# A change to a kernel

A Trainium2 kernel in Tile. Each change is traced through the code before it is run; then its result is given, and at the end why.

## The inputs

From the reference program:

~~~python
D_MODEL = 1024
BATCH = 1
SEQ = 256
DEPTH = 2
N_META = 16
CHUNK = 128
PAD = CHUNK
ROPE_THETA = 10000.0
EPS = 1e-6
LB_FLOOR = 1e-30
RET_HEADS = 4
RET_DK = 128
RET_DV = 256
HG_HEADS = 8
HG_DK = 128
HG_DV = 128
DA_HEADS = 8
DA_DH = 64
DA_DV = 2 * DA_DH
N_BRANCH = 3
BRANCH_WIDTH = 1024
D_FF = 2816
CONV_W = 3
Q_BLOCK = 128
MASK_VALUE = -1e30
RET_QK_W = RET_HEADS * RET_DK
RET_V_W = RET_HEADS * RET_DV
HG_K_W = HG_HEADS * HG_DK
HG_V_W = HG_HEADS * HG_DV
DA_QK_W = DA_HEADS * 2 * DA_DH
DA_V_W = DA_HEADS * DA_DV
IN_SPLITS = (RET_QK_W, RET_QK_W, RET_V_W, RET_V_W, HG_K_W, HG_K_W, HG_V_W, HG_V_W, DA_QK_W, DA_QK_W, DA_V_W, N_BRANCH * D_MODEL)
IN_WIDTH = sum(IN_SPLITS)
F32 = jnp.float32
MLA_HEADS = 4
MLA_Q_RANK = 256
MLA_KV_RANK = 128
MLA_NOPE = 64
MLA_ROPE = 32
MLA_V = 64
CONV_WIDTH = 256
CONV_K = 3
DSA_HEADS = 4
DSA_HEAD_DIM = 64
IDX_HEADS = 8
IDX_DIM = 32
DSA_TOPK_MAX = 256
GLA_HEADS = 4
GLA_DK = 32
GLA_DV = 64
GLA_GATE_RANK = 16
GLA_TAU = 16.0
def setup_inputs(seed=0):
    out = dict(first_inputs(seed))
    for name, value in second_inputs(seed + 1).items():
        if name != "x":
            out[name + "_2"] = value
    return out
def setup_inputs(seed=0):
    import zlib
    import numpy as np
    out = dict(_drawn_inputs(seed))
    spreads = {}
    factors = {'mla_q_norm_g_2': 6.956, 'mla_kv_norm_g_2': 3.991, 'gla_b_gate_2': 2.868}
    for name, (base, spread) in spreads.items():
        noise = np.random.default_rng([zlib.crc32(name.encode()), seed]).standard_normal(out[name].shape)
        drawn = base * np.exp(spread * noise) if base else spread * noise
        out[name] = __import__('jax').numpy.asarray(drawn.astype(out[name].dtype))
    for name, factor in factors.items():
        out[name] = (out[name] * factor).astype(out[name].dtype)
    return out
~~~

## The kernel

This version passes the check below. Parts that the changes do not touch are left out, as marked.

~~~python
import math
from collections import deque
from contextlib import ExitStack
import numpy as np
import concourse.bass as bass
import concourse.tile as tile
from concourse import mybir
from concourse._compat import with_exitstack
F32 = mybir.dt.float32
F32R = mybir.dt.float32r
BF16 = mybir.dt.bfloat16
U8 = mybir.dt.uint8
# ... lines 13 to 16 left out
P = 128
D = 1024
KD = D // P
SEQ = 256
NM = 16
NT = NM + SEQ
DEPTH = 2
DFF = 2816
KF = DFF // P
EPS = 1e-6
# ... lines 27 to 29 left out
BR1 = (1, 2, 0)
# ... lines 31 to 40 left out
for _n, _w in (("cq", 256), ("ckv", 128), ("krope", 32), ("cb", 256), ("cc", 256), ("cx", 256),
               ("dq", 256), ("dk", 64), ("dv", 64), ("iq", 256), ("ik", 32), ("iw", 8),
               ("gq", 128), ("gk", 128), ("gv", 256), ("glr", 16), ("gr", 256), ("gate", 4096)):
# ... lines 44 to 46 left out
def shape_constants():
    f = np.float32
    t = np.arange(NT, dtype=f)
# ... lines 50 to 55 left out
    same = (q[:, None] // NM) == (q[None, :] // NM)
# ... lines 57 to 67 left out
    cols = np.stack([inv2, sg2, even, 1.0 - even], axis=1)
    c1 = np.concatenate([ident, caus, metam, cda, sda, cre, sre, cols], axis=1).astype(f)
# ... lines 70 to 77 left out
    qq = np.arange(SEQ)
    gap = qq[None, :] - k[:, None]
    d0 = np.where(gap[:, None, :] >= 0, np.exp(lg[None, :, None] * np.maximum(gap, 0)[:, None, :]), 0.0) * sc
    dm = np.zeros((P, 2, SEQ))
# ... lines 82 to 89 left out
VECS = (("nmix", "norm_mix_g"), ("nffn", "norm_ffn_g"), ("nfin", "norm_final_g"), ("lb", "hg_lb"),
        ("sub", "da_subln_g"), ("amix", "attn_norm_g_2"), ("affn", "ffn_norm_g_2"), ("afin", "final_norm_g_2"),
# ... lines 92 to 94 left out
for _n, _w in (("nmix", 16), ("nffn", 16), ("nfin", 8), ("lb", 16), ("sub", 2), ("amix", 16), ("affn", 16),
# ... lines 96 to 101 left out
def weight_plan():
    units, chunks = {}, []
    def unit(key, kind, w, nk, cols):
        nf = sum(c[1] for c in cols)
        step = max(1, CHUNK // nf)
        for k0 in range(0, nk, step):
            n = min(step, nk - k0)
            chunks.append((n, nf, [(c[2] if len(c) > 2 else w, k0, n, c[0], c[1]) for c in cols]))
        units.setdefault(key, []).append((kind, nk, nf, -(-nk // step)))
    def feats(key, w, nk, c0, nf, first_k=False):
        c = c0
        while c < c0 + nf:
            wd = 512 if first_k and c == c0 and nf >= 512 else 256
            unit(key, "k" if wd == 512 else "f", w, nk, [(c, wd)])
            c += wd
    for li in range(DEPTH):
        w = ("w_in", li)
        o = dict(rq=0, rk=512, rv=1024, rg=2048, hq=3072, hf=4096, hi=5120, hg=6144, dq=7168, dk=8192, dv=9216, mg=10240)
        for g in range(2):
            for i, nm in enumerate(("hf", "hq", "hi", "hg")):
                feats((li, nm, g), w, KD, o[nm] + 512 * g, 512, first_k=(g == 0 and i == 0))
        for g in range(2):
            for nm in ("dk", "dq", "dv"):
                feats((li, nm, g), w, KD, o[nm] + 512 * g, 512)
        for nm in ("rk", "rq"):
            feats((li, nm, 0), w, KD, o[nm], 512)
        for g in range(2):
            for nm in ("rv", "rg"):
                feats((li, nm, g), w, KD, o[nm] + 512 * g, 512)
        for i, br in enumerate(BR1):
            for b in BR1[i + (i > 0):i + 2]:
                feats((li, "mg", b), w, KD, o["mg"] + 1024 * b, 1024)
            feats((li, "wb", br), ("w_branch", li, br), KD, 0, 1024)
        for i in range(2):
            unit((li, "wo", i), "k", ("w_out", li), KD, [(512 * i, 512)])
        for j in range(KF // 2):
            wf = ("w_ffn_in", li)
            if j == 0:
                unit((li, "fi", j), "k", wf, KD, [(0, 256), (DFF, 256)])
            else:
# ... lines 142 to 145 left out
    for li in range(DEPTH):
        w = ("w_in_2", li)
        o = IN2
        unit((li, "2a"), "k", w, KD, [(o["iq"], 256), (o["cq"], 256)])
        unit((li, "2misc"), "f", w, KD, [(o["krope"], 32), (o["krope"] + 16, 16), (o["krope"], 16), (o["ik"], 40), (o["glr"], 24)])
        unit((li, "2b"), "f", w, KD, [(o["ckv"], 128), (o["dk"], 128)])
# ... lines 152 to 162 left out
        for i, br in enumerate(BR2):
            for b in BR2[i + (i > 0):i + 2]:
                feats((li, "2gate", b), w, KD, o["gate"] + 1024 * b, 1024)
            for c in (0, 512):
                unit((li, "2wb", br), "f", ("w_branch_2", li, br), 2, [(c, 512)])
# ... lines 168 to 179 left out
def lay_out(x):
# ... lines 181 to 183 left out
    for i, (nk, nf, srcs) in enumerate(chunks):
# ... lines 185 to 194 left out
    xt = xt.reshape(KD, P, NT).transpose(1, 0, 2).reshape(P, -1)
    out = {"ws": ws, "xv": np.concatenate(vec + [xt], axis=1), "cvw": conv.reshape(DEPTH, -1, P).transpose(2, 0, 1)}
    return {n: np.ascontiguousarray(v) for n, v in out.items()}
class Stream:
    def __init__(self, tc, src, chunks, raw_pool, hl_pool, raw_bufs, ahead):
        self.tc, self.nc = tc, tc.nc
        self.src, self.chunks = src, chunks
        self.raw_pool, self.hl_pool = raw_pool, hl_pool
        self.raw_bufs, self.ahead = raw_bufs, ahead
        self.raws, self.parts = {}, {}
        self.small = 4
        self.n_dma = self.n_split = self.n_get = 0
    def _dma(self):
# ... lines 208 to 210 left out
        raw = self.raw_pool.tile([P, BLOCK], F32, name="wraw", tag="wraw")
        for j, (nk, nf, _) in enumerate(self.chunks[i:i + 2]):
# ... lines 213 to 220 left out
    def _split(self):
# ... lines 222 to 227 left out
        raw = self.raws.pop(i)
        h = self.hl_pool.tile([P, nk, nf], F32R, name="wh", tag="wh")
        l = self.hl_pool.tile([P, nk, nf], F32R, name="wl", tag="wl")
        self.nc.scalar.activation(h, raw, AF.Copy)
        self.nc.vector.tensor_tensor(l, raw, h.bitcast(F32), ALU.subtract)
# ... lines 233 to 236 left out
    def get(self):
# ... lines 238 to 241 left out
        return self.parts.pop(i)
class Background:
    def __init__(self):
        self.lanes = [deque(), deque(), deque()]
        self.turn = 0
        self.credit = 0.0
    def add(self, g, lane=0, key=None):
# ... lines 249 to 268 left out
    def need(self, *keys):
        def left():
            return [l for l, q in enumerate(self.lanes) if any(k in keys for k, _ in q)]
# ... lines 272 to 275 left out
def kernel_body(ctx: ExitStack, tc: tile.TileContext, a: dict):
    nc = tc.nc
    V, S, T, G = nc.vector, nc.scalar, nc.tensor, nc.gpsimd
    PSUM = bass.MemoryType.PSUM
    const = ctx.enter_context(tc.tile_pool(name="const", bufs=1))
    rawp = ctx.enter_context(tc.tile_pool(name="rawp", bufs=RAWB))
# ... lines 282 to 288 stand in the diff
        return pools["act"].tile(list(shape), dt, name=name, tag="t1", bufs=pools["n1"])
    def sm(name, shape, dt=F32):
        return pools["act"].tile(list(shape), dt, name=name, tag="sm", bufs=24)
    def one(name, shape, dt=F32):
        return pools["act"].tile(list(shape), dt, name=name, tag=name, bufs=1)
    def psm(name, shape):
        return ps_mx.tile(list(shape), F32, name=name, tag="mx")
    tt, ts, stt = V.tensor_tensor, V.tensor_scalar, V.scalar_tensor_tensor
    b1 = ExitStack()
    pools["act"] = b1.enter_context(tc.tile_pool(name="act1", bufs=1))
    xv = const.tile([P, NVEC + KD * NT], F32, name="xv")
    vec, XR = xv[:, 0:NVEC], xv[:, NVEC:].rearrange("p (k t) -> p k t", t=NT)
    c1 = const.tile([P, 3 * P + 4 * NT + 4], F32, name="c1")
    cvw = const.tile([P, DEPTH, 4 * 2 * KF], F32, name="cvw")
    ident = c1[:, 0:P]
    o0 = 3 * P
    cda, sda = c1[:, o0:o0 + NT], c1[:, o0 + NT:o0 + 2 * NT]
    cre, sre = c1[:, o0 + 2 * NT:o0 + 3 * NT], c1[:, o0 + 3 * NT:o0 + 4 * NT]
    ccol = c1[:, o0 + 4 * NT:]
    lmask = const.tile([P, len(LEVELS), P], U8, name="lmask")
    ident_b = const.tile([P, P], BF16, name="ident_b")
    caus_b = const.tile([P, P], BF16, name="caus_b")
    metam_b = const.tile([P, P], BF16, name="metam_b")
# ... lines 312 to 319 stand in the diff
    units, chunks = weight_plan()
    st = Stream(tc, a["ws"], chunks, rawp, hlp, RAWB, AHEAD)
    bg = Background()
    def lin(key, xs, n, evac, nbg=1, each=None, mx=False):
        idx = 0
        for kind, nk, nf, nch in units[key]:
            nft = nf // P
            if kind == "k":
                pss = [ps_lin.tile([P, 512], F32, name="lin", tag="lin") for _ in range(nft)]
                k = 0
                for _ in range(nch):
                    h, l = st.get()
                    for kk in range(h.shape[1]):
                        xh, xl = xs(k)
                        for f in range(nft):
                            hf, lf = h[:, kk, f * P:(f + 1) * P], l[:, kk, f * P:(f + 1) * P]
                            T.matmul(pss[f][:, :n], hf, xh, start=(k == 0), stop=False)
                            T.matmul(pss[f][:, :n], lf, xh, start=False, stop=False)
                            T.matmul(pss[f][:, :n], hf, xl, start=False, stop=(k == nk - 1))
# ... lines 339 to 346 left out
            else:
                chs = [st.get() for _ in range(nch)]
                for f in range(nft):
                    ps = psm("linm", (P, 512)) if mx else ps_lin.tile([P, 512], F32, name="lin", tag="lin")
                    k = 0
                    for h, l in chs:
                        for kk in range(h.shape[1]):
                            xh, xl = xs(k)
                            hf, lf = h[:, kk, f * P:(f + 1) * P], l[:, kk, f * P:(f + 1) * P]
                            T.matmul(ps[:, :n], hf, xh, start=(k == 0), stop=False)
                            T.matmul(ps[:, :n], lf, xh, start=False, stop=False)
                            T.matmul(ps[:, :n], hf, xl, start=False, stop=(k == nk - 1))
# ... lines 359 to 369 left out
            S.preload_act_table_set(LNEXP)
    def sigmoid(pairs):
        act_batch([(o, i, AF.Sigmoid) for o, i in pairs])
    def silu(o, i, last):
        if last:
# ... lines 375 to 387 stand in the diff
    def split(h, l, x):
# ... lines 389 to 436 stand in the diff
        nc.sync.dma_start(xv[:, c:e], a["xv"][:, c:e])
        c = e
        if j < 4:
            st._dma()
# ... lines 441 to 444 left out
    lmf = t4("lmf", shape=(P, len(LEVELS), P))
# ... lines 446 to 448 left out
    for i, t in enumerate((ident_b, caus_b, metam_b)):
        V.tensor_copy(t, c1[:, i * P:(i + 1) * P])
    def rope_tile(out, ps, cR, sR, half, scale, q0=0):
        sw = t1("ropesw", shape=(P, NT - q0))
        out, cR, sR = out[:, q0:], cR[:, q0:], sR[:, q0:]
        for b in range(0, P, 2 * half):
            S.activation(sw[b:b + half], ps[b + half:b + 2 * half], AF.Copy, scale=scale)
            S.activation(sw[b + half:b + 2 * half], ps[b:b + half], AF.Copy, scale=scale)
        stt(out, ps, scale, cR, ALU.mult, ALU.mult)
        tt(sw, sw, sR, ALU.mult)
        tt(out, out, sw, ALU.add)
    def v_natural(vT, name):
        res = t4(name, shape=(P, 2, 4, P))
# ... lines 462 to 467 left out
    def mixer1(li, xp):
        q0 = NM - 2 if li + 1 == DEPTH else 0
        R = xp.R
        xp.normalize()
        S.preload_act_table_set(LNEXP)
        if li:
            h0, h1 = vcol("lb", 0, 8), vcol("lb", 8, 8)
# ... lines 475 to 477 left out
            for i, h in enumerate((h0, h1)):
                tt(lbt[:, i], h, m, ALU.subtract)
# ... lines 480 to 484 left out
            ts(lbt[:, 1], lbt[:, 1], LB_FLOOR, None, ALU.max)
        BH = {b: [None, None] for b in range(3)}
        BL = {b: [None, None] for b in range(3)}
        def new_branch(b, g):
            if BH[b][g] is None:
                BH[b][g] = t4(f"bh{b}{g}", F32R)
                BL[b][g] = t4(f"bl{b}{g}", F32R)
# ... lines 492 to 495 left out
        def hgrn(g, f, k, q, vT, gt):
            hs = range(4)
            m0 = 64 * g
            qf = t4("hqf")
            tt(qf, q, f, ALU.mult)
            at0 = t4("hat0", shape=(P, 4, SEQ))
            at1 = t1("hat1", shape=(P, 4, P))
            eb, ebt, o = {1: f}, t4("heb"), 0
            for s in (2, 4, 8, 16, 32, 64, 128):
                nb = (NT if s <= NM else SEQ) // s
                eb[s] = ebt.rearrange("p h t -> p (h t)")[:, o:o + 4 * nb].rearrange("p (h b) -> p h b", h=4)
                o += 4 * nb
# ... lines 508 to 519 left out
            def update(s):
# ... lines 521 to 523 left out
                nb = (NT - o) // (2 * s)
                for x, a0, c in ((k, 0, 1), (qf, s, 0)):
                    xv = x[:, :, o:].rearrange("p h (b c) -> p h b c", c=2 * s)[:, :, :, a0:a0 + s]
                    tt(xv, xv, ev[:, :, :, c:c + 1].to_broadcast([P, 4, nb, s]), ALU.mult)
# ... lines 528 to 579 left out
            for h in hs:
                r0 = m0 + 32 * (h // 2)
# ... lines 582 to 584 left out
            for hp in range(2):
                po = psm("hpo", (P, 2, 2, P))
                r0 = m0 + 32 * hp
# ... lines 588 to 598 left out
        def head_norm(po):
            p, n, w = po.shape
            sq, ms, u, r = t1("fsq", shape=(p, w)), sm("fms", (p, n)), sm("fu", (p, n)), sm("fr", (p, n))
# ... lines 602 to 612 left out
        def finish(dh, dl, x, sg=None, gcol=None):
            if gcol is None:
                o = t1("fg", shape=tuple(x.shape))
                tt(o, x, sg, ALU.mult)
                split(dh, dl, o)
            else:
                S.activation(dh, x, AF.Identity, scale=gcol)
                stt(dl, x, gcol, dh.bitcast(F32), ALU.mult, ALU.subtract)
# ... lines 621 to 692 left out
        def da(g, q, k, vT):
# ... lines 694 to 702 left out
            n0, n1 = NM + P, NT
            W = {}
            def soft(h):
# ... lines 706 to 711 left out
                sums = sm("dsum", (P, 2, 2))
                for m in range(2):
                    r0 = 64 * m
# ... lines 715 to 717 left out
                    T.matmul(ps[:, n0:], q[r0:r0 + 64, h, NM + P:], k[r0:r0 + 64, h, :], start=True, stop=False)
                    T.matmul(ps[:, n0 + n0:], ident_b, caus_b, start=False, stop=True)
                    for i, sl in enumerate((slice(0, n0), slice(n0, n0 + n1))):
                        V.tensor_reduce(nmx[:, m, i:i + 1], ps[:, sl], AX.X, ALU.max, negate=True)
                        S.activation(p[:, m, sl], ps[:, sl], AF.Exp, bias=nmx[:, m, i:i + 1], accum_out=sums[:, m, i:i + 1])
                V.reciprocal(sums, sums)
                ts(sums[:, 1], sums[:, 1], nlam[:, 0:1], None, ALU.mult)
                for i, sl in enumerate((slice(0, n0), slice(n0, n0 + n1))):
                    ts(w[:, j, sl], p[:, 0, sl], sums[:, 0, i:i + 1], None, ALU.mult)
                    stt(w[:, j, sl], p[:, 1, sl], sums[:, 1, i:i + 1], w[:, j, sl], ALU.mult, ALU.add)
            def flip(hp):
                w = W.pop(hp)
                r0 = 64 * g + 32 * hp
                pm = psm("dpm", (P, SEQ))
                wm = t1("dwm", shape=(P, 2, 2, NM))
                for i in range(2):
                    V.tensor_copy(wm[:, i], w[:, :, i * n0:i * n0 + NM])
                    T.matmul(pm[r0:r0 + 32, i * P:(i + 1) * P], wm[:, i].rearrange("p j t -> p (j t)"), ident,
                             start=True, stop=True)
                wtm = t1("dwtm", shape=(P, 2, SEQ))
                for j in range(2):
                    ts(wtm[r0:r0 + 32, j], pm[r0:r0 + 32], ccol[r0:r0 + 32, 2 + j:3 + j], None, ALU.mult)
# ... lines 740 to 749 left out
            def values(hp, wtm, wts):
                r0 = 64 * g + 32 * hp
                po = psm("dpo", (P, 2, 2, P))
                for j in range(2):
                    h, wt = 2 * hp + j, wts[j]
                    for i in range(2):
# ... lines 756 to 758 left out
                        T.matmul(po[:, i, j], wtm[r0:r0 + 32, j, i * P:(i + 1) * P], dvst[r0:r0 + 32], start=False, stop=True)
# ... lines 760 to 779 left out
        def da_meta():
            p = t1("dmp", shape=(P, 2, P))
            nmx, sums = sm("nmx", (P, 2)), sm("dsum", (P, 2))
            for m in range(2):
                r0 = 64 * m
                ps = psm("dps", (P, P))
                T.matmul(ps, dm["q"][r0:r0 + 64].rearrange("p h t -> p (h t)"),
                         dm["k"][r0:r0 + 64].rearrange("p h t -> p (h t)"), start=True, stop=False)
                T.matmul(ps, ident_b, metam_b, start=False, stop=True)
                V.tensor_reduce(nmx[:, m:m + 1], ps, AX.X, ALU.max, negate=True)
                S.activation(p[:, m], ps, AF.Exp, bias=nmx[:, m:m + 1], accum_out=sums[:, m:m + 1])
            V.reciprocal(sums, sums)
            ts(sums[:, 1:2], sums[:, 1:2], nlam[:, 0:1], None, ALU.mult)
            w = t1("dmw", shape=(P, P))
            ts(w, p[:, 0], sums[:, 0:1], None, ALU.mult)
            stt(w, p[:, 1], sums[:, 1:2], w, ALU.mult, ALU.add)
# ... lines 796 to 803 left out
        for g in range(2):
            q, k, vT = (t4(f"d{n}") for n in ("q", "k", "v"))
            lin((li, "dk", g), xp.xs, NT, lambda i, ps: rope_tile(k[:, i], ps, cda, sda, 32, 1.0), 2)
            if q0:
                G.memset(q[:, :, 0:q0], 0.0)
            lin((li, "dq", g), from_t(xp.xs, q0), NT - q0, lambda i, ps: rope_tile(q[:, i], ps, cda, sda, 32, 0.125, q0), 2)
            run_rows((li, "dv", g), vT, 2)
            bg.add(da(g, q, k, vT), 1, ("d", g))
        bg.add(da_meta(), 1, "dm")
        rq, rk = t4("rq"), t4("rk")
        lin((li, "rk", 0), xp.xs, NT, lambda i, ps: rope_tile(rk[:, i], ps, cre, sre, 64, 1.0), 2)
        if q0:
            G.memset(rq[:, :, 0:q0], 0.0)
        lin((li, "rq", 0), from_t(xp.xs, q0), NT - q0, lambda i, ps: rope_tile(rq[:, i], ps, cre, sre, 64, 1.0, q0), 2)
        rvst = one("rvst", [64, 2, P], F32)
        rsg = one("rsg", [P, 2, 4, NM], F32)
        def ret(g, vT, gt, rcd, rcm):
            vn = v_natural(vT, "rvn")
# ... lines 822 to 830 left out
            for j in range(2):
                V.tensor_copy(kmp[:, j, NM * j:NM * j + NM], rk[:, 2 * g + j, 0:NM])
            pm = psm("rpm", (P, 2, SEQ))
            r0 = 32 * g
            for j in range(2):
                T.matmul(pm[r0:r0 + 32, j], kmp[:, j], rq[:, 2 * g + j, NM:], start=True, stop=True)
            atm = t1("ratm", shape=(P, 2, SEQ))
            tt(atm[r0:r0 + 32], pm[r0:r0 + 32], rcm[r0:r0 + 32, 0:2 * SEQ].rearrange("p (a b) -> p a b", b=SEQ), ALU.mult)
            yield
            for j in range(2):
                h = 2 * g + j
                ps = psm("rps", (P, 3 * P))
                T.matmul(ps[:, 0:SEQ], rk[:, h, NM:NM + P], rq[:, h, NM:], start=True, stop=True)
                T.matmul(ps[:, SEQ:], rk[:, h, NM + P:], rq[:, h, NM + P:], start=True, stop=True)
                at = t1("rat", shape=(P, 3 * P))
                tt(at[:, 0:SEQ], ps[:, 0:SEQ], rcd[:, h], ALU.mult)
                tt(at[:, SEQ:], ps[:, SEQ:], rcd[:, h, 0:P], ALU.mult)
                yield
                po = psm("rpo", (P, 2, 2 * P))
                for i in range(2):
                    T.matmul(po[:, i], at[:, i * P:(i + 1) * P], vn[:, 0, 2 * j:2 * j + 2], start=True, stop=False)
                    if i:
                        T.matmul(po[:, i], at[:, SEQ:], vn[:, 1, 2 * j:2 * j + 2], start=False, stop=False)
                    T.matmul(po[:, i], atm[r0:r0 + 32, j, i * P:(i + 1) * P], rvst[r0:r0 + 32], start=False, stop=True)
# ... lines 855 to 858 left out
        def ret_meta(rcm):
            ps = psm("rps", (P, 64))
            km, qm = t1("rkm", shape=(P, 4, NM)), t1("rqm", shape=(P, 4, NM))
            V.tensor_copy(km, rk[:, :, 0:NM])
            V.tensor_copy(qm, rq[:, :, 0:NM])
            T.matmul(ps[0:64], km.rearrange("p h t -> p (h t)"), qm, start=True, stop=True)
            at = t1("rat", shape=(64, 64))
            tt(at, ps[0:64], rcm[0:64, 2 * SEQ:2 * SEQ + 64], ALU.mult)
# ... lines 867 to 871 left out
            pt = psm("fpt", (P, 2, 4, NM))
            for f in range(2):
                T.transpose(pt[:, f].rearrange("p h t -> p (h t)"), o[:, 0, f * P:(f + 1) * P], ident[0:64, 0:64])
            for g in range(2):
                for f in range(2):
                    dh, dl = (x[0][g].rearrange("p (h f) t -> p h f t", f=2)[:, :, f, 0:NM] for x in (BH, BL))
                    finish(dh, dl, pt[:, f, 2 * g:2 * g + 2], rsg[:, f, 2 * g:2 * g + 2])
            yield
        rcd, rcm = t4("rcd", shape=(P, 4, SEQ)), t4("rcm", shape=(P, 2 * SEQ + 64))
        nc.sync.dma_start(rcd, a["rc"][:, 0:4 * SEQ].rearrange("p (h q) -> p h q", q=SEQ))
        nc.sync.dma_start(rcm, a["rc"][:, 4 * SEQ:])
        for g in range(2):
            vT, gt = t4("rv"), t4("rg")
            run_rows((li, "rv", g), vT, 2)
            run_rows((li, "rg", g), gt, 2, t0=q0)
            act_batch([(gt, gt, AF.Silu)])
            for j in range(2):
                for hf in range(2):
                    V.tensor_copy(rsg[:, hf, 2 * g + j], gt[:, 2 * j + hf, 0:NM])
            bg.add(ret(g, vT, gt, rcd, rcm), 1, ("r", g))
        bg.add(ret_meta(rcm), 1, "rm")
        y = [None, None]
# ... lines 894 to 900 stand in the diff
                    sigmoid([(t[:, :, q0:], t[:, :, q0:]) for t in sig])
            lin((li, "mg", b), from_t(xp.xs, q0), NT - q0, ev_g, 3)
        for bi, b in enumerate(BR1):
            for nb in BR1[bi + (bi > 0):bi + 2]:
# ... lines 905 to 911 stand in the diff
                yL = [t4(f"yl{i}", F32R) for i in range(2)]
            def ev_b(i, ps):
                sg, yt = sig[i // 4][:, i % 4, q0:], y[i // 4][:, i % 4, q0:]
                if bi == 0:
                    tt(yt, ps, sg, ALU.mult)
                else:
                    tt(sg, ps, sg, ALU.mult)
                    tt(yt, yt, sg, ALU.add)
# ... lines 920 to 926 stand in the diff
                x = XR[:, j, q0:]
                tt(x, x, ps, ALU.add)
                xp2.tile(j, x)
            lin((li, "wo", i), lambda k: (yH[k // 4][:, k % 4, q0:], yL[k // 4][:, k % 4, q0:]), NT - q0, ev_o)
        return xp2
    def ffn1(li, xp, nxt, last):
        R, n = xp.R, xp.n
        xp.normalize()
        hH = [t4(f"fh{i}", F32R) for i in range(6)]
        hL = [t4(f"fl{i}", F32R) for i in range(6)]
        def conv(ps, ft, first):
            u = ps
            c = t1("cc", shape=(P, n))
            if first:
                u = t1("cu", shape=(P, n))
                tt(u, ps, R, ALU.mult)
            w = cvw[:, li]
            S.activation(c, u, AF.Identity, scale=w[:, 88 + ft:89 + ft], bias=w[:, 132 + ft:133 + ft])
            stt(c[:, 1:], u[:, :n - 1], w[:, 44 + ft:45 + ft], c[:, 1:], ALU.mult, ALU.add)
            stt(c[:, 2:], u[:, :n - 2], w[:, ft:ft + 1], c[:, 2:], ALU.mult, ALU.add)
# ... lines 947 to 961 left out
        t0 = n - SEQ if last else 0
        for i in range(2):
            def ev_o(f, ps):
                j = 4 * i + f
                x = XR[:, j, NM if last else 0:]
# ... lines 967 to 1001 stand in the diff
        pi = t1("pos_i", I32, (P, SEQ))
        psrc = a["positions_2"]
        nc.sync.dma_start(pi, bass.AP(tensor=psrc.tensor, offset=psrc.offset, ap=[[0, P], [1, SEQ]]))
        ang, n, r = (t1(f"pos_{x}", shape=(P, SEQ)) for x in "anr")
        V.tensor_copy(ang, pi)
        ts(ang, ang, ccol[:, 0:1], None, ALU.mult)
        big = 1.5 * 2.0 ** 23
        ts(n, ang, 1.0 / (2 * math.pi), big, ALU.mult, ALU.add)
        ts(n, n, -big, None, ALU.add)
# ... lines 1011 to 1013 left out
        stt(r, n, -c_1, ang, ALU.mult, ALU.add)
        stt(r, n, -c_2, r, ALU.mult, ALU.add)
        stt(r, n, -c_3, r, ALU.mult, ALU.add)
        lim = 3.1415925
        ts(r, r, lim, -lim, ALU.min, ALU.max)
        S.activation(n, r, AF.Sin)
        ts(sin2, n, ccol[:, 1:2], None, ALU.mult)
        stt(r, r, -1.0, r, ALU.mult, ALU.max)
        V.memset(hpi, math.pi / 2)
        S.activation(cos2, r, AF.Sin, scale=-1.0, bias=hpi)
    hpi = const.tile([P, 1], F32, name="hpi")
# ... lines 1025 to 1035 left out
    for li in range(DEPTH):
        nc.sync.dma_start(gup[104:120, li], a["gla_w_gate_up_2"][li])
    N2 = SEQ
# ... lines 1039 to 1042 left out
    def mixer2(li, xp):
        R = xp.R
# ... lines 1045 to 1048 left out
        def rows(dst, scale=1.0):
            def ev(i, ps):
                S.activation(dst[:, i], ps, AF.Copy, scale=scale)
            return ev
        def attention(b, scores, m0, m1, vn):
            for hp in range(2):
                po = psm("apo", (P, N2))
                for j in range(2):
                    h = 2 * hp + j
                    ps = psm("aps", (P, 3 * P))
                    for sl, qs, ks, mk, msl in ((slice(0, P), slice(0, P), slice(0, P), m0, slice(0, P)),
                                                (slice(P, 3 * P), slice(P, N2), slice(0, N2), m1,
                                                 slice(3 * P - m1.shape[-1], 3 * P))):
                        for x, (qt, kt) in enumerate(scores(h)):
                            T.matmul(ps[:, sl], qt[:, qs], kt[:, ks], start=(x == 0), stop=False)
                        T.matmul(ps[:, msl], ident_b, mk, start=False, stop=True)
                    p = t1("ap", shape=(P, 3 * P))
                    nmx, sums = sm("anmx", (P, 2)), sm("asum", (P, 2))
                    for i, sl in enumerate((slice(0, P), slice(P, 3 * P))):
                        V.tensor_reduce(nmx[:, i:i + 1], ps[:, sl], AX.X, ALU.max, negate=True)
                        S.activation(p[:, sl], ps[:, sl], AF.Exp, bias=nmx[:, i:i + 1], accum_out=sums[:, i:i + 1])
                    V.reciprocal(sums, sums)
                    for i, sl in enumerate((slice(0, P), slice(P, 3 * P))):
                        ts(p[:, sl], p[:, sl], sums[:, i:i + 1], None, ALU.mult)
# ... lines 1073 to 1084 left out
        iq, cq = w2("iq"), w2("cq")
        ikr, krr, glw = (t1(n, shape=(P, N2)) for n in ("ikr", "krr", "glw"))
        tab = t1("rtab", shape=(P, 2, N2))
        tt(tab[0:64, 0], cos2[0:64], R[0:64], ALU.mult)
        tt(tab[0:64, 1], sin2[0:64], R[0:64], ALU.mult)
        def ev_a(i, ps):
            tt((iq if i < 2 else cq)[:, i % 2], ps, R, ALU.mult)
        lin((li, "2a"), xp.raw, N2, ev_a)
        xp.norm(1)
        def ev_misc(i, ps):
# ... lines 1095 to 1099 left out
            for q in range(4):
                tt(ikr[32 * q:32 * q + 32], ps[64:96], R[64:96], ALU.mult)
            tt(glw[96:128], ps[96:128], R[96:128], ALU.mult)
# ... lines 1103 to 1106 left out
        def indexer():
# ... lines 1108 to 1111 left out
            ts(iw, pi[:, :, 0:8], 1.0 / 16, None, ALU.mult)
            s0, s1 = t1("is0", shape=(P, P)), t1("is1", shape=(P, N2))
            yield
            for h in range(8):
                r0 = 32 * (h % 4)
                ps = psm("ips", (P, 3 * P))
                qt, kt = iq[r0:r0 + 32, h // 4], ikr[r0:r0 + 32]
# ... lines 1119 to 1122 left out
                for i, (dst, sl) in enumerate(((s0, slice(0, P)), (s1, slice(P, 3 * P)))):
                    if h == 0:
                        ts(dst, rl[:, sl], iw[:, i, h:h + 1], None, ALU.mult)
                    else:
                        stt(dst, rl[:, sl], iw[:, i, h:h + 1], dst, ALU.mult, ALU.add)
# ... lines 1128 to 1130 left out
            for x, dst, n in ((s0, sel0, P), (s1, sel1, N2)):
# ... lines 1132 to 1139 left out
                ts(x, x, low, NEG, ALU.not_equal, ALU.mult)
# ... lines 1141 to 1143 left out
        ckv = t1("ckv", shape=(P, N2))
# ... lines 1145 to 1147 left out
        def ev_b(i, ps):
            if i == 0:
                tt(ckv, ps, R, ALU.mult)
            else:
                for q in range(2):
                    tt(dkr[64 * q:64 * q + 64], ps[0:64], R[0:64], ALU.mult)
                tt(dvT[64:128], ps[64:128], R[64:128], ALU.mult)
        lin((li, "2b"), xp.raw, N2, ev_b, each=lambda: xp.norm(1), mx=True)
        bg.add(indexer(), 0, 'ix')
        qh, ql = w2("mqh", F32R), w2("mql", F32R)
        kh, kl = w2("mkh", F32R, 1), w2("mkl", F32R, 1)
        sq = t1("msq", shape=(P, 2, N2))
        tt(sq, cq, cq, ALU.mult)
        sk = t1("msk", shape=(P, N2))
        tt(sk, ckv, ckv, ALU.mult)
        dq = w2("dq")
        lin((li, "2dq"), xp.raw, N2, lambda i, ps: stt(dq[:, i], ps, 0.125, R, ALU.mult, ALU.mult),
            each=lambda: xp.norm(2), mx=True)
        ms = psm("mms", (P, N2))
        for j in range(2):
            T.matmul(ms, ones[:, 2], sq[:, j], start=(j == 0), stop=(j == 1))
        Rq = rsqrt(ms, (P, N2), "mq")
        ms = psm("mms", (P, N2))
        T.matmul(ms, ones[:, 1], sk, start=True, stop=True)
        Rk = rsqrt(ms, (P, N2), "mk")
        for j in range(2):
            gc = vcol("mq", 2 * li + j)
            S.activation(qh[:, j], cq[:, j], AF.Identity, scale=gc)
            stt(ql[:, j], cq[:, j], gc, qh[:, j].bitcast(F32), ALU.mult, ALU.subtract)
        gc = vcol("mkv", li)
        S.activation(kh[:, 0], ckv, AF.Identity, scale=gc)
        stt(kl[:, 0], ckv, gc, kh[:, 0].bitcast(F32), ALU.mult, ALU.subtract)
        tq = t1("mtq", shape=(P, 2, N2))
# ... lines 1181 to 1186 stand in the diff
        lin((li, "2gqk"), xp.xs, N2, ev_g)
        gv, gr = w2("gv"), w2("gr")
        lin((li, "2gv"), xp.xs, N2, rows(gv))
        lin((li, "2gr"), xp.xs, N2, rows(gr))
        sg = w2("gsig")
        sigmoid([(sg, gr)])
        tt(gr, gr, sg, ALU.mult)
        def gla():
# ... lines 1195 to 1197 left out
            ts(z, pz, vcol("gb", li), None, ALU.add)
            stt(e, z, -1.0, z, ALU.mult, ALU.min)
            S.activation(e, e, AF.Exp)
            S.activation(e, e, AF.Ln, bias=1.0)
            stt(z, z, 0.0, e, ALU.min, ALU.subtract)
# ... lines 1203 to 1210 left out
            ts(sb[:, 0:N2], z, 1.0 / 16, None, ALU.mult)
            S.activation(eb[:, 0:N2], sb[:, 0:N2], AF.Exp)
            o, nb = 0, N2
            while nb > 2:
                sv = sb[:, o:o + nb].rearrange("p (b c) -> p b c", c=2)
                tt(sb[:, o + nb:o + nb + nb // 2], sv[:, :, 0], sv[:, :, 1], ALU.add)
                o, nb = o + nb, nb // 2
            S.activation(eb[:, N2:o + nb], sb[:, N2:o + nb], AF.Exp)
# ... lines 1219 to 1224 left out
            for s in (1, 2, 4, 8, 16, 32, 64):
# ... lines 1226 to 1242 left out
                nb = N2 // s
                ev = eb[:, o:o + nb].rearrange("p (b c) -> p b c", c=2)
                o += nb
                for x, a0, c in ((gk, 0, 1), (qf, s, 0)):
                    xv = x.rearrange("p (b c) -> p b c", c=2 * s)[:, :, a0:a0 + s]
                    tt(xv, xv, ev[:, :, c:c + 1].to_broadcast([P, nb // 2, s]), ALU.mult)
# ... lines 1249 to 1255 left out
            for hp in range(2):
# ... lines 1257 to 1268 left out
                ms = psm("gms", (P, N2))
                T.matmul(ms, bo64, s_, start=True, stop=True)
                r = rsqrt(ms, (P, N2), "gr")
                stt(o, o, vcol("gn", li), r, ALU.mult, ALU.mult)
# ... lines 1273 to 1276 left out
        def ev_q(i, ps):
            if i < 2:
                stt(qn[:, i], ps, msc, Rq, ALU.mult, ALU.mult)
# ... lines 1280 to 1316 left out
        def ev_cb(i, ps):
            y = t1("cy", shape=(P, N2))
            wc = [vcol("cw", 6 * li + 2 * j + i) for j in range(3)]
            u = cx[:, i]
            ts(y, u, wc[2], None, ALU.mult)
            stt(y[:, 1:], u[:, :N2 - 1], wc[1], y[:, 1:], ALU.mult, ALU.add)
            stt(y[:, 2:], u[:, :N2 - 2], wc[0], y[:, 2:], ALU.mult, ALU.add)
# ... lines 1324 to 1327 left out
        gates = {}
        def gate(b):
            sig = gates[b] = [w2("mg") for _ in range(4)]
            def ev_gate(i, ps):
                S.activation(half(sig, i), ps, AF.Copy)
                if i == KD - 1:
                    sigmoid([(t, t) for t in sig])
            lin((li, "2gate", b), xp.xs, N2, ev_gate, 2)
        for bi, b in enumerate(BR2):
            for nb in BR2[bi + (bi > 0):bi + 2]:
                gate(nb)
            sig = gates.pop(b)
            if bi == 0:
                y = [w2("y") for _ in range(4)]
            bg.need(b)
            if bi == 3:
                yH = [w2("yh", F32R) for _ in range(4)]
                yL = [w2("yl", F32R) for _ in range(4)]
            def ev_br(i, ps):
                sg, yt = half(sig, i), half(y, i)
                if bi == 0:
                    tt(yt, ps, sg, ALU.mult)
                else:
                    tt(sg, ps, sg, ALU.mult)
                    tt(yt, yt, sg, ALU.add)
# ... lines 1353 to 1359 stand in the diff
                tt(X(j), X(j), ps, ALU.add)
                xp2.tile(j, X(j))
            lin((li, "2wo", i), lambda k: (half(yH, k), half(yL, k)), N2, ev_o)
        return xp2
    gat = con2.tile([P, 4, 3, P], F32, name="gat")
# ... lines 1365 to 1369 left out
    class Output:
        def __init__(self):
            self.acc = t1("nacc", shape=(P, N2))
            self.pt = {}
            self.po = [[psm(f"po{i}{j}", (P, 4, P)) for j in range(2)] for i in range(2)]
        def tile(self, j, x):
            if j == 0:
                S.activation(self.acc, x, AF.Square)
            else:
                sq = t1("xsq", shape=(P, N2))
                S.activation(sq, x, AF.Square)
                tt(self.acc, self.acc, sq, ALU.add)
            xg = t1("xg", shape=(P, N2))
            S.activation(xg, x, AF.Identity, scale=vcol("afin", j))
            for i in range(2):
                T.transpose(self.po[i][j // 4][:, j % 4], xg[:, i * P:(i + 1) * P], ident)
        def finish(self):
            ms = ps_lin.tile([P, 512], F32, name="oms", tag="lin")
            for i in range(2):
                T.matmul(ms[:, i:i + 1], self.acc[:, i * P:(i + 1) * P], ones[:, 0, 0:1], start=True, stop=True)
            r = rsqrt(ms[:, 0:2], (P, 2), "or", lambda n, shape: sm(n, shape))
            for i in range(2):
                for j in range(2):
                    v = t1("ot")
                    if j:
                        S.activation(v, self.po[i][j], AF.Identity, scale=r[:, i:i + 1])
                    else:
                        ts(v, self.po[i][j].rearrange("p a c -> p (a c)"), r[:, i:i + 1], None, ALU.mult)
                    nc.sync.dma_start(a["out"][0, i * P:(i + 1) * P, 512 * j:512 * j + 512], v)
    def ffn2(li, xp, nxt):
        R = xp.R
# ... lines 1401 to 1403 left out
        for j in range(KF // 2):
            gs = {}
            def ev(i, ps):
                if i < 2:
                    g = t1("fg", shape=(P, N2))
                    if j < 2:
                        tt(g, ps, R, ALU.mult)
                    silu(g, g if j < 2 else ps, 2 * j + i == KF - 1)
                    gs[i] = g
                else:
# ... lines 1414 to 1416 left out
                    if j < 2:
                        tt(u, u, R, ALU.mult)
# ... lines 1419 to 1421 left out
        for i in range(2):
            def ev_o(f, ps):
                j = 4 * i + f
                tt(X(j), X(j), ps, ALU.add)
                nxt.tile(j, X(j))
            lin((li, "2fo", i), lambda k: (half(hH, k), half(hL, k)), N2, ev_o)
# ... lines 1428 to 1434 stand in the diff
    import concourse.bacc as bacc
    from concourse.bass_utils import run_bass_kernel_spmd
    nc = bacc.Bacc("TRN2", target_bir_lowering=False, num_devices=1)
    arrays, args = {}, {}
    inputs = {n: np.asarray(v) for n, v in inputs.items()}
# ... lines 1440 to 1446 left out
    args["out"] = nc.dram_tensor("out_0_dram", (1, SEQ, D), F32, kind="ExternalOutput").ap()
# ... lines 1448 to 1451 left out
~~~

## The check

Each version is built for the chip and then run in the instruction-level simulator with its race detector on. The run must end, and the outputs must be finite and agree with the reference within bounds. A version can fail by a data race, a semaphore race, a deadlock, NaN or inf, wrong values, a read of memory that it has not written, or a refusal by the build. The simulator fills memory that was never written with NaN and refuses most reads of bytes that still belong to an earlier tile. Tile gives a tile its slot at its first write; tiles of one tag take their slots in the order in which the code first writes them, while other ready work may be reordered; a deadlock over slots is found when the kernel is built.

## Change 1, to the kernel above

~~~diff
--- before.py
+++ after.py
@@ -282,7 +282,7 @@
     hlp = ctx.enter_context(tc.tile_pool(name="hlp", bufs=HLB))
     ps_lin = ctx.enter_context(tc.tile_pool(name="ps_lin", bufs=4, space=PSUM))
     ps_mx = ctx.enter_context(tc.tile_pool(name="ps_mx", bufs=4, space=PSUM))
-    pools = {"n4": 23, "n1": 7}
+    pools = {"n4": 19, "n1": 7}
     def t4(name, dt=F32, shape=(P, 4, NT)):
         return pools["act"].tile(list(shape), dt, name=name, tag="t4", bufs=pools["n4"])
     def t1(name, dt=F32, shape=(P, 512)):
@@ -312,8 +312,10 @@
     ones = const.tile([P, 3, P], F32, name="ones")
     for i, v in enumerate((D, P, 256)):
         V.memset(ones[:, i], 1.0 / v)
-    eps = const.tile([P, 1], F32, name="eps")
-    V.memset(eps, EPS)
+    eps = const.tile([P, 2], F32, name="eps")
+    V.memset(eps[:, 0:1], EPS)
+    V.memset(eps[:, 1:2], EPS * EPS)
+    xraw = [const.tile([P, KD, NT], F32R, name=f"xraw{x}") for x in "hl"]
     def vcol(name, i, w=1):
         c = VCOL[name] + i
         return vec[:, c:c + w]
@@ -375,13 +377,13 @@
             act_batch([(o, i, AF.Silu)])
         else:
             S.activation(o, i, AF.Silu)
-    def rsqrt(ms, shape, name, pool=t1):
+    def rsqrt(ms, shape, name, pool=t1, add=EPS):
         u = pool(name + "u", shape=shape)
         r0 = pool(name + "r0", shape=shape)
         r = pool(name + "r", shape=shape)
-        S.activation(u, ms, AF.Ln, bias=eps[:shape[0]])
+        S.activation(u, ms, AF.Ln, bias=eps[:shape[0], 0:1] if add == EPS else eps[:shape[0], 1:2])
         S.activation(r0, u, AF.Exp, scale=-0.5)
-        stt(u, ms, EPS, r0, ALU.add, ALU.mult)
+        stt(u, ms, add, r0, ALU.add, ALU.mult)
         stt(u, u, -0.5, r0, ALU.mult, ALU.mult)
         stt(r, u, 1.5, r0, ALU.add, ALU.mult)
         return r
@@ -389,48 +391,74 @@
         S.activation(h, x, AF.Copy)
         tt(l, x, h.bitcast(F32), ALU.subtract)
     class XPrep:
-        def __init__(self, gname, gi, n):
-            self.g, self.gi, self.n = gname, gi, n
+        def __init__(self, cols, n):
+            self.g, self.n = cols, n
             self.per = 4 if n > SEQ else 2
-            mk = t4 if n > SEQ else t1
-            self.h = [mk(f"xh{i}", F32R, (P, self.per, n)) for i in range(KD // self.per)]
-            self.l = [mk(f"xl{i}", F32R, (P, self.per, n)) for i in range(KD // self.per)]
-            self.h2 = self.l2 = None
             self.acc = t1("xacc", shape=(P, n))
             self.x = []
             self.R = None
+            self.done = 0
+        def square(self, acc, j, x, **kw):
+            if j == 0:
+                S.activation(acc, x, AF.Square, **kw)
+            else:
+                sq = t1("xsq", shape=(P, self.n))
+                S.activation(sq, x, AF.Square, **kw)
+                tt(acc, acc, sq, ALU.add)
         def tile(self, j, x):
             self.x.append(x)
-            gc = vcol(self.g, self.gi * KD + j)
             h, l = self.raw(j)
-            S.activation(h, x, AF.Identity, scale=gc)
-            stt(l, x, gc, h.bitcast(F32), ALU.mult, ALU.subtract)
-            if j == 0:
-                S.activation(self.acc, x, AF.Square)
-            else:
-                sq = t1("xsq", shape=(P, self.n))
-                S.activation(sq, x, AF.Square)
-                tt(self.acc, self.acc, sq, ALU.add)
+            S.activation(h, x, AF.Identity, scale=self.g[j])
+            stt(l, x, self.g[j], h.bitcast(F32), ALU.mult, ALU.subtract)
+            self.sums(j, x)
+        def mean(self, acc):
+            ms = psm("xms", (P, self.n))
+            T.matmul(ms, ones[:, 0], acc, start=True, stop=True)
+            return ms
+        def sums(self, j, x):
+            self.square(self.acc, j, x)
             if j == KD - 1:
-                ms = psm("xms", (P, self.n))
-                T.matmul(ms, ones[:, 0], self.acc, start=True, stop=True)
-                self.R = rsqrt(ms, (P, self.n), "xr", t1)
+                self.R = rsqrt(self.mean(self.acc), (P, self.n), "xr", t1)
         def normalize(self):
             mk = t4 if self.n > SEQ else t1
             self.h2 = [mk(f"xn{i}", F32R, (P, self.per, self.n)) for i in range(KD // self.per)]
             self.l2 = [mk(f"xm{i}", F32R, (P, self.per, self.n)) for i in range(KD // self.per)]
-            self.done = 0
         def norm(self, n):
             for j in range(self.done, min(KD, self.done + n)):
                 u = t1("xnu", shape=(P, self.n))
-                stt(u, self.x[j], vcol(self.g, self.gi * KD + j), self.R, ALU.mult, ALU.mult)
+                stt(u, self.x[j], self.g[j], self.R, ALU.mult, ALU.mult)
                 split(*self.xs(j), u)
                 self.done += 1
         def raw(self, k):
-            return self.h[k // self.per][:, k % self.per], self.l[k // self.per][:, k % self.per]
+            return xraw[0][:, k, 0:self.n], xraw[1][:, k, 0:self.n]
         def xs(self, k):
             return self.h2[k // self.per][:, k % self.per], self.l2[k // self.per][:, k % self.per]
-    xp = XPrep("nmix", 0, NT)
+    class XPrep2(XPrep):
+        def __init__(self, g1, g2, n):
+            both = const.tile([P, KD], F32, name="gboth")
+            for j in range(KD):
+                tt(both[:, j:j + 1], g1[j], g2[j], ALU.mult)
+            super().__init__([both[:, j:j + 1] for j in range(KD)], n)
+            self.g1 = g1
+            self.acc, self.acc2 = (const.tile([P, n], F32, name=f"xacc{i}") for i in range(2))
+            self.means = [const.tile([P, n], F32, name=f"xmean{i}") for i in range(2)]
+        def sums(self, j, x):
+            self.square(self.acc, j, x)
+            self.square(self.acc2, j, x, scale=self.g1[j])
+            if j == KD - 1:
+                m1, m2 = self.means
+                ts(m1, self.mean(self.acc), 1.0, None, ALU.mult)
+                stt(m2, m1, EPS, self.mean(self.acc2), ALU.mult, ALU.add)
+        def finish(self):
+            m1, m2 = self.means
+            self.R = rsqrt(m2, (P, self.n), "xr", t1, EPS * EPS)
+        def scale_x(self):
+            r = rsqrt(self.means[0], (P, self.n), "xr", t1)
+            for x, g in zip(self.x, self.g1):
+                stt(x, x, g, r, ALU.mult, ALU.mult)
+    def gains(name, li):
+        return [vcol(name, li * KD + j) for j in range(KD)]
+    xp = XPrep(gains("nmix", 0), NT)
     c = 0
     for j in range(0, KD, 2):
         e = NVEC + (j + 2) * NT
@@ -894,7 +922,11 @@
         yH, yL = [None, None], [None, None]
         gates = {}
         def gate(b):
-            sig = gates[b] = [t4("mg0"), t4("mg1")]
+            if b == BR1[0]:
+                sig = [xraw[1][:, 4 * i:4 * i + 4].bitcast(F32) for i in range(2)]
+            else:
+                sig = [t4("mg0"), t4("mg1")]
+            gates[b] = sig
             def ev_g(i, ps):
                 S.activation(sig[i // 4][:, i % 4, q0:], ps, AF.Copy)
                 if i == KD - 1:
@@ -905,7 +937,7 @@
                 gate(nb)
             sig = gates.pop(b)
             if bi == 0:
-                y = [t4("y0"), t4("y1")]
+                y = [xraw[0][:, 4 * i:4 * i + 4].bitcast(F32) for i in range(2)]
             bg.need(*{1: ("hm",), 2: ("dm",), 0: ("rm",)}[b])
             if bi == 2:
                 yH = [t4(f"yh{i}", F32R) for i in range(2)]
@@ -920,7 +952,7 @@
                 if bi == 2:
                     split(yH[i // 4][:, i % 4, q0:], yL[i // 4][:, i % 4, q0:], yt)
             lin((li, "wb", b), lambda k: (BH[b][k // 4][:, k % 4, q0:], BL[b][k // 4][:, k % 4, q0:]), NT - q0, ev_b, 3)
-        xp2 = XPrep("nffn", li, NT - q0)
+        xp2 = XPrep(gains("nffn", li), NT - q0)
         for i in range(2):
             def ev_o(f, ps):
                 j = 4 * i + f
@@ -967,35 +999,18 @@
                 tt(x, x, ps, ALU.add)
                 nxt.tile(j, x)
             lin((li, "fo", i), lambda k: (hH[k // 4][:, k % 4, t0:n], hL[k // 4][:, k % 4, t0:n]), n - t0, ev_o)
-    class FinalNorm:
-        def __init__(self, n):
-            self.n = n
-            self.acc = const.tile([P, n], F32, name="nacc")
-        def tile(self, j, x):
-            if j == 0:
-                S.activation(self.acc, x, AF.Square)
-            else:
-                sq = t1("xsq", shape=(P, self.n))
-                S.activation(sq, x, AF.Square)
-                tt(self.acc, self.acc, sq, ALU.add)
     for li in range(DEPTH):
         xp2 = mixer1(li, xp)
         last = li + 1 == DEPTH
-        xp = FinalNorm(SEQ) if last else XPrep("nmix", li + 1, NT)
+        xp = XPrep2(gains("nfin", 0), gains("amix", 0), SEQ) if last else XPrep(gains("nmix", li + 1), NT)
         ffn1(li, xp2, xp, last)
     b1.close()
-    pools["n1"] = 46
+    pools["n1"] = 37
     con2 = ctx.enter_context(tc.tile_pool(name="con2", bufs=1))
     pools["act"] = ctx.enter_context(tc.tile_pool(name="act2", bufs=1))
     def X(j):
         return XR[:, j, NM:]
-    ms = psm("xms", (P, SEQ))
-    T.matmul(ms, ones[:, 0], xp.acc, start=True, stop=True)
-    R = rsqrt(ms, (P, SEQ), "xr")
-    xp = XPrep("amix", 0, SEQ)
-    for j in range(KD):
-        stt(X(j), X(j), vcol("nfin", j), R, ALU.mult, ALU.mult)
-        xp.tile(j, X(j))
+    xp.finish()
     cos2 = const.tile([P, SEQ], F32, name="cos2")
     sin2 = const.tile([P, SEQ], F32, name="sin2")
     def rotary_tables():
@@ -1181,6 +1196,8 @@
         msc = 96.0 ** -0.5
         stt(tq[:, 0], cos2, msc, Rq, ALU.mult, ALU.mult)
         stt(tq[:, 1], sin2, msc, Rq, ALU.mult, ALU.mult)
+        if li == 0:
+            xp.scale_x()
         gq, gk = (t1(n, shape=(P, N2)) for n in ("gq", "gk"))
         def ev_g(i, ps):
             S.activation((gq, gk)[i], ps, AF.Copy, scale=(32.0 ** -0.5, 1.0)[i])
@@ -1353,7 +1370,7 @@
                 if bi == 3:
                     split(half(yH, i), half(yL, i), yt)
             lin((li, "2wb", b), lambda k: (CH[b][:, k], CL[b][:, k]), N2, ev_br, 2)
-        xp2 = XPrep("affn", li, N2)
+        xp2 = XPrep(gains("affn", li), N2)
         for i in range(2):
             def ev_o(f, ps):
                 j = 4 * i + f
@@ -1428,7 +1445,7 @@
     for li in range(DEPTH):
         xp2 = mixer2(li, xp)
         last = li + 1 == DEPTH
-        xp = Output() if last else XPrep("amix", li + 1, N2)
+        xp = Output() if last else XPrep(gains("amix", li + 1), N2)
         ffn2(li, xp2, xp)
     xp.finish()
 def kernel(**inputs):
~~~

### Trace

**Step 1. Hunks in order.**
- `pools["n4"]` goes from 23 to 19: tag "t4" in the first phase loses four slots.
- `eps` becomes [P, 2] with two memsets. `xraw` adds two const F32R tiles [P, 8, 272].
- `rsqrt` gains `add`, which selects an eps column and an immediate.
- `XPrep` takes gain columns, loses its own h/l tiles, and uses `xraw` through `raw`. `square`, `mean` and `sums` are split out. `XPrep2` is new, with const tiles gboth, xacc0/1 and xmean0/1.
- `gate` in mixer1 places the sigmoids of `BR1[0]` in `xraw[1]`, and `y` goes in `xraw[0]`.
- Constructor calls use `gains(...)`.
- `FinalNorm` goes, and so does the block that scaled X and prepared "amix". `xp.finish()` stands there instead. `n1` goes from 46 to 37.
- `xp.scale_x()` is added in mixer2 for li 0.

**Step 2. Is the merged norm the same function?** The old path made x1 = x·g1·r1 with r1 = (m1+e)^-1/2, then x1·g2·r2 with r2 = (r1²·m2+e)^-1/2, where m2 is the mean of (x·g1)². The product r1·r2 is (m2 + e·m1 + e²)^-1/2. The code forms `stt(m2, m1, EPS, self.mean(self.acc2), ALU.mult, ALU.add)`, which is e·m1 + mean, and `finish` calls rsqrt with `EPS * EPS`. In rsqrt, `add == EPS` is false for 1e-12, so column 1 is the Ln bias, and the refinement adds the same 1e-12. `square(..., scale=self.g1[j])` gives Square(g1·x), since the Trainium skill's ScalarE page puts scale before the function. `mean` uses `ones[:, 0]` = 1/1024. The algebra holds.

**Step 3. Operand legality.** The m2 line reads one SBUF tensor and one PSUM tensor; the PSUM page permits VectorE at most one PSUM tensor input, so it is legal. `ts(m1, self.mean(self.acc), 1.0, ...)` reads one PSUM tile. `tt(both..., g1[j], g2[j])` reads two [P, 1] SBUF columns starting at partition 0. `scale=self.g1[j]` is a per-partition pointer. The matmul moving operand `xraw[0][:, k, 0:self.n]` is unit-step with n of 272, 258 or 256, below 512.

**Step 4. Who writes the new names before they are read?** j = 0 writes all of acc and acc2 through Square. j = 1..7 add "xsq", and at j = 7 both means are written. `gboth` is filled in eight columns at construction, from `vec`, which the start loads. `super().__init__` makes a t1 "xacc" tile that is then replaced; it is never written, so it takes no slot. The means and accumulators live in const, so `b1.close()` does not end them. `finish` runs after `pools["act"]` is set to act2, so its t1 tiles come from the open pool. `R` is set before `mixer2` reads `R = xp.R`.

**Step 5. Does scale_x come too early for norm?** `norm` now multiplies unscaled x by g1·g2·R, so all eight tiles must be normalized first. norm(1) follows 2a. 2b has two feature tiles at norm(1), giving 3 if `each` is called once per feature tile. 2dq has two at norm(2), giving 7. 2misc has widths 32+32+40+24 = 128, one tile; its call is in lines left out, and one more gives 8. Independently, `lin((li, "2gqk"), xp.xs, ...)` directly after scale_x reads k = 0..7, so passing code needs all eight by then. `zip(self.x, self.g1)` covers eight views of `XR[:, j, NM:]`, width 256 like r. The first later X use shown is `tt(X(j), X(j), ps, ALU.add)` in "2wo", which therefore sees x1, the proper residual.

**Step 6. Is xraw overwritten while its contents matter?** Handovers traced:
- Mixer1: raw feeds the first projections; everything printed after them uses `xp.xs`. Gate 1 then writes xraw[1] and y writes xraw[0].
- Trips, BR1 = (1, 2, 0): bi 0 makes gates 1 and 2 and pops 1; bi 1 makes gate 0; bi 2 makes none. Only gate 1 is in xraw[1]. y stays in xraw[0] through bi 2, where `split` moves it to yH/yL.
- "wo" reads yH/yL, and its evacuation calls `xp2.tile`, which rewrites both xraw tiles after y and gate 1 are dead.
- ffn1 and ffn2 use raw only in their earliest projections, with R, and "fo", or "2fo" for li 0, rewrites it through `nxt.tile`.
Each reuse is one tile seen through slices and bitcasts, so Tile orders writes after the earlier reads. Columns 0:q0 of y stay unread, as all uses are `q0:`. Element size is equal in F32 and F32R, so strides hold. Each later F32R matmul reads data rewritten by F32R-output instructions in `tile`.

**Step 7. t4 slots.** Old raw needed 4 tiles. At bi 0 the old code added mg 4 plus y 2 of 23, leaving 17; the new adds 2 of 19, again 17. At bi 1 the old had mg 4 plus y 2, leaving 17; the new has 4 of 19, leaving 15. Others there: xn/xm 4, branches 2 and 0 up to 8, and rq, rk, rcd, rcm 4 if the ret lane still runs: 16. That would exceed 15, so the lane's progress decides. Before this, each evacuation of gates 1, 2 and "wb" 1 (8 tiles each) asked for 3 background units, and the lanes' step rules are left out. With the ret lane ended, 12 remain and fit. Earlier, in hgrn, the old code could reuse the dead raw slots, which the new cannot; lines 621-692, where `hgrn`'s inputs are made, are left out. No overflow can be shown, though this is a real exposure.

**Step 8. t1 slots and space.** ffn2 holds hidden halves 22, xn/xm 8 and a few temporaries, roughly 35 against 37. Mixer2's totals hinge on left-out helpers. In SBUF, 2·8·272·4 = 17408 B of xraw equals 4·4352 B of t4. XPrep2 adds 4·1024+32 B less nacc's 1024. In phase 2, nine t1 slots give back 18432 B. Net growth is 2 to 3 KiB, and the total cannot be formed.

**Step 9. Other eps users.** `eps` is now two columns wide. The printed user slices it; `head_norm`'s body is left out and is not guessed at.

**Step 10. PSUM.** `mean` takes one ps_mx slot per call, two in succession, each with a single VectorE reader for XPrep2. There are four slots, so no hold cycle appears.

**Step 11. Weighing.** Step 7's 19 slots give the leading fault, a possible build deadlock, but no printed line establishes it. A refusal through space or a hidden `eps` reader comes next. The riskiest new access is scale_x's in-place write of X, closed by `lin((li, "2gqk"), xp.xs, ...)` needing all eight norms beforehand. The forecast is a pass, with moderate confidence.

Verdict before the run: it passes the check (chance of passing: 69 in 100).

### Result

The version deadlocked.

~~~text
DeadlockException: Deadlock detected!
Tile rvn_4133 (needed by I-4139, InstActivation from kernel.py::494) is waiting for a slot of tag 't4' of pool 'act1' (bufs=19); all of that tag's slots are held by bh00_3895, bh10_1583, bh11_2415, bh20_2656, bh21_3226, bl00_3896, bl10_1584, bl11_2416, bl20_2657, bl21_3227, rcd_3479, rcm_3480, rg_3740, rk_2903, rq_2902, xm0_166, xm1_167, xn0_164, xn1_165.
Tile lin_4628 (needed by I-4629, InstMatmult from kernel.py::358) is waiting for a slot of tag 'lin' (without tag= or offset=, a tile's tag is its name) of pool 'ps_lin' (bufs=4); all of that tag's slots are held by lin_4504, lin_4530, lin_4566, lin_4592.
Tile wh_4680 (needed by I-4682, InstActivation from kernel.py::231) is waiting for a slot of tag 'wh' (without tag= or offset=, a tile's tag is its name) of pool 'hlp' (bufs=5); all of that tag's slots are held by wh_4498, wh_4556, wh_4560, wh_4618, wh_4622.
Tile wraw_4626 (needed by I-4627, InstDMACopy from kernel.py::219) is waiting for a slot of tag 'wraw' (without tag= or offset=, a tile's tag is its name) of pool 'rawp' (bufs=3); all of that tag's slots are held by wraw_4435, wraw_4502, wraw_4564.
If the tiles on a line above must be live at the same time, raise bufs= for their tag or give some of them another tag.
  line 1465, in kernel: with tile.TileContext(nc) as tc:
~~~

## Trying a fix

Step 7 suspected the 19 slots but counted them at the gates; the message stops earlier, in the retention lane. The `t4` line has 19 holders: xn/xm 4, branch pairs 10, rq, rk, rcd, rcm 4, rg 1. `rvn_4133` is the twentieth. With bh00 held and rg_3740 the only rg, it is likely the second `ret`. That generator also needs bh01 and bl01, so up to 22 tiles, which `"n4": 19` cannot hold. The old 23 could, because raw's four slots were then dead. The lin, wh and wraw lines are work queued behind. A repair must lend `xraw`, idle until gate 1, to four long-lived tiles, and end their readers before gate 1 and `y` overwrite it. Raising `n4` would spend SBUF of unknown slack.

~~~diff
--- before.py
+++ after.py
@@ -839,5 +839,5 @@
             bg.add(da(g, q, k, vT), 1, ("d", g))
         bg.add(da_meta(), 1, "dm")
-        rq, rk = t4("rq"), t4("rk")
+        rq, rk = (xraw[0][:, 4 * i:4 * i + 4].bitcast(F32) for i in range(2))
         lin((li, "rk", 0), xp.xs, NT, lambda i, ps: rope_tile(rk[:, i], ps, cre, sre, 64, 1.0), 2)
         if q0:
@@ -906,5 +906,6 @@
                     finish(dh, dl, pt[:, f, 2 * g:2 * g + 2], rsg[:, f, 2 * g:2 * g + 2])
             yield
-        rcd, rcm = t4("rcd", shape=(P, 4, SEQ)), t4("rcm", shape=(P, 2 * SEQ + 64))
+        rcd = xraw[1][:, 0:4].bitcast(F32)[:, :, 0:SEQ]
+        rcm = xraw[1][:, 4:8].bitcast(F32).rearrange("p k t -> p (k t)")[:, 0:2 * SEQ + 64]
         nc.sync.dma_start(rcd, a["rc"][:, 0:4 * SEQ].rearrange("p (h q) -> p h q", q=SEQ))
         nc.sync.dma_start(rcm, a["rc"][:, 4 * SEQ:])
@@ -919,4 +920,5 @@
             bg.add(ret(g, vT, gt, rcd, rcm), 1, ("r", g))
         bg.add(ret_meta(rcm), 1, "rm")
+        bg.need("rm")
         y = [None, None]
         yH, yL = [None, None], [None, None]
~~~

The second `ret` now needs xn/xm 4, branches 12, rg and rvn: 18 of 19. Gate 2 then makes 18, and SBUF does not grow. `bg.need("rm")` places every read of the four views before gate 1 writes `xraw`. New risks are F32 matmuls on bitcast views of rq and rk, a raw read in left-out lines after "rk", and a later fault, such as phase 2's t1 count or space, that this deadlock hid. Chance of passing: 66 in 100.

The patched version was refused by the build.

~~~text
DOES NOT COMPILE: [INTERNAL_ERROR] [NCC_INLA001] Unhandled exception with message: === BIR verification failed ===
Reason: Instruction output is consumed by FP32r matmult I-195 but is not rounded to FP32r
Instruction: I-2940
Opcode: TensorScalarPtr
Instruction Source: (TensorScalarPtr: I-2940)Source Kernel "kernel:"File "kernel.py",line 485
Output index: 0
Argument AP:
Access Pattern: [[2176,128],[1,272]]
Offset: 1088
Memory Location: {xrawh_87}@SB<0,36256>(128x8704)#Internal DebugInfo: <xrawh_87||[128, 8, 272]>
[cut]
~~~

### A second try, on top of the first

The deadlock is gone: the run reached the build's verifier, so the first cause stands, but its patch relied on a bitcast that the build refuses. Offset 1088 of `xrawh_87` is k = 4, the view given to rk, and I-2940 is the rotary's F32 `stt` into it. I-195 is an earlier FP32r matmult on the raw halves, so the verifier judges by memory location, not by order: a write such as this `stt` to a tile that such a matmult reads must be rounded. Change 1's own `y` and `BR1[0]` gates are F32 bitcasts of `xraw` and carry the same slip, hidden by the deadlock. Rounding these values would lose accuracy. A repair must reuse the bytes through separate tiles: one const tag with four slots, passed from raw to rq, rk, rcd, rcm, then to gate and `y`.

~~~diff
--- before.py
+++ after.py
@@ -316,5 +316,6 @@
     V.memset(eps[:, 0:1], EPS)
     V.memset(eps[:, 1:2], EPS * EPS)
-    xraw = [const.tile([P, KD, NT], F32R, name=f"xraw{x}") for x in "hl"]
+    def xr(name, dt=F32, shape=(P, 4, NT)):
+        return const.tile(list(shape), dt, name=name, tag="xraw", bufs=4)
     def vcol(name, i, w=1):
         c = VCOL[name] + i
@@ -395,4 +396,6 @@
             self.g, self.n = cols, n
             self.per = 4 if n > SEQ else 2
+            self.h = [xr(f"xh{i}", F32R, (P, 4, n)) for i in range(2)]
+            self.l = [xr(f"xl{i}", F32R, (P, 4, n)) for i in range(2)]
             self.acc = t1("xacc", shape=(P, n))
             self.x = []
@@ -431,5 +434,5 @@
                 self.done += 1
         def raw(self, k):
-            return xraw[0][:, k, 0:self.n], xraw[1][:, k, 0:self.n]
+            return self.h[k // 4][:, k % 4], self.l[k // 4][:, k % 4]
         def xs(self, k):
             return self.h2[k // self.per][:, k % self.per], self.l2[k // self.per][:, k % self.per]
@@ -839,5 +842,5 @@
             bg.add(da(g, q, k, vT), 1, ("d", g))
         bg.add(da_meta(), 1, "dm")
-        rq, rk = (xraw[0][:, 4 * i:4 * i + 4].bitcast(F32) for i in range(2))
+        rq, rk = xr("rq"), xr("rk")
         lin((li, "rk", 0), xp.xs, NT, lambda i, ps: rope_tile(rk[:, i], ps, cre, sre, 64, 1.0), 2)
         if q0:
@@ -906,6 +909,5 @@
                     finish(dh, dl, pt[:, f, 2 * g:2 * g + 2], rsg[:, f, 2 * g:2 * g + 2])
             yield
-        rcd = xraw[1][:, 0:4].bitcast(F32)[:, :, 0:SEQ]
-        rcm = xraw[1][:, 4:8].bitcast(F32).rearrange("p k t -> p (k t)")[:, 0:2 * SEQ + 64]
+        rcd, rcm = xr("rcd", shape=(P, 4, SEQ)), xr("rcm", shape=(P, 2 * SEQ + 64))
         nc.sync.dma_start(rcd, a["rc"][:, 0:4 * SEQ].rearrange("p (h q) -> p h q", q=SEQ))
         nc.sync.dma_start(rcm, a["rc"][:, 4 * SEQ:])
@@ -926,5 +928,5 @@
         def gate(b):
             if b == BR1[0]:
-                sig = [xraw[1][:, 4 * i:4 * i + 4].bitcast(F32) for i in range(2)]
+                sig = [xr("mg0"), xr("mg1")]
             else:
                 sig = [t4("mg0"), t4("mg1")]
@@ -940,5 +942,5 @@
             sig = gates.pop(b)
             if bi == 0:
-                y = [xraw[0][:, 4 * i:4 * i + 4].bitcast(F32) for i in range(2)]
+                y = [xr("y0"), xr("y1")]
             bg.need(*{1: ("hm",), 2: ("dm",), 0: ("rm",)}[b])
             if bi == 2:
~~~

Each tile now has one element type, so no F32 writer touches a location that an FP32r matmult reads. Four slots of 4352 B equal the old 17408 B. Each generation of four is first written after the last read of the one before, which `bg.need("rm")` secures for gate 1, so no slot cycle is expected. Remaining risks are a left-out line that names `xraw` or reads raw late, and a phase 2 slot count not yet tested alone. Chance of passing: 77 in 100.

The patched version passed the check.

The run confirms that the separate tiles satisfy the build and that 19 "t4" slots then suffice; it was not run on a chip. The patch cures both faults for the check and keeps the change's 19 "t4" slots and its merged norm. It saves no bytes in the first phase, since the const tag holds the 17408 B that the four slots held. It gives up the background overlap of the remaining "ret" work with the gate projections, since `bg.need("rm")` drains that lane first. No run tested that line alone. That raw is idle by "rk", and that `bg.need("rm")` runs everything queued before "rm" in its lane, rest partly on left-out lines.

## Why change 1 failed

A tile waits until a slot of its tag is released; the message states this. Before the change, dead raw tiles gave their slots back to "t4". A tile that lives in the const pool under its own name gives nothing back.

The first try showed a second fault. The build's verifier refused an unrounded write to a memory location that an FP32r matmult reads, although that write was numbered after that matmult. That it asks this of other such writes is inferred from this refusal and from the pass with separate tiles. A bitcast view keeps the location, so an F32 `stt` through it is refused even if rounded data replaces it later. The change's own gate and `y` views were of the same kind. Earlier, F32 and F32R data were separate tiles that could use the same "t4" slot in turn. One tag of four slots restores that for the moved bytes.

On a chip. The build stops while the instructions are being ordered, so no program exists and nothing reaches a chip.

The trace in hindsight. Step 7 compared "leaving 17" on both sides only once gates and `y` were placed, and gave no count for the moment before gate 2 took "t4" slots; the message's list of holders has no `mg0` or `mg1`. Its "16" at bi 1 left out `t4("rg")` and the rvn result. It rightly had no branch-1 pairs there, but before "wb" 1 those hold 4 more slots. It then fell back on "With the ret lane ended, 12 remain and fit", the easier case, although `bg.add(ret(g, vT, gt, rcd, rcm), 1, ("r", g))` lets the lane run during the gates. Step 11 ranked this fault first, yet forecast a pass.

Step 6 also misjudged its ground. It accepted F32 bitcasts of `xraw` because "Each later F32R matmul reads data rewritten by F32R-output instructions". The first try met the build's refusal at a view of the same kind, so rewriting before the read is not enough. No run brought the change's own gate and `y` views alone to the verifier, so that it refuses them too is inferred.

To carry over. When buffers move from a shared tag to a permanent tile and the tag loses as many slots, count the live tiles at the tag's fullest moment, including later tiles that reused the moved buffers' slots. Do not write unrounded F32 data through a bitcast into a tile that an FP32r matmult reads; give that data a tile of its own, which may share the slot through the tag. Reading such a tile through a bitcast is accepted, as `split` does with `h.bitcast(F32)`.
